# A change to a kernel

A Trainium2 kernel in Tile for eight cores. Each change is traced through the code before it is run; then its result is given, and at the end why.

## The reference

~~~python
import jax
import jax.numpy as jnp
from jax import lax
import numpy as np
D_MODEL = 1024
BATCH = 1
SEQ = 512
DEPTH = 2
N_A_LAYERS = DEPTH // 2
N_B_LAYERS = DEPTH - N_A_LAYERS
HEAD_DIM = 64
MIX_WIDTH = D_MODEL
MEM_HEADS = 4
MEM_WIDTH = MEM_HEADS * HEAD_DIM
MAIN_WIDTH = MIX_WIDTH - MEM_WIDTH
CHUNK = 128
A_GROUPS = 6
A_GROUP_DIM = MAIN_WIDTH // A_GROUPS
FOX_HEADS = MAIN_WIDTH // HEAD_DIM
Q_BLOCK = 128
N_MEM = 256
D_FF = -(-8 * D_MODEL // (3 * 256)) * 256
RMS_EPS = 1e-6
LN_EPS = 1e-5
FORGET_BIAS = 4.0
kernel_name = "yoco_gmlp_fox_memory_hybrid"
def rmsnorm(x, g):
    xf = x.astype(jnp.float32)
    y = xf * lax.rsqrt(jnp.mean(xf * xf, axis=-1, keepdims=True) + RMS_EPS)
    return (y * g.astype(jnp.float32)).astype(x.dtype)
def layernorm(x, g, b):
    xf = x.astype(jnp.float32)
    mu = jnp.mean(xf, axis=-1, keepdims=True)
    xc = xf - mu
    y = xc * lax.rsqrt(jnp.mean(xc * xc, axis=-1, keepdims=True) + LN_EPS)
    return (y * g.astype(jnp.float32) + b.astype(jnp.float32)).astype(x.dtype)
def memory_attention(q_mem, mem_n, w_mem_kv):
    B, S, _ = q_mem.shape
    M = mem_n.shape[1]
    k, v = jnp.split(mem_n @ w_mem_kv, 2, axis=-1)
    q = q_mem.reshape(B, S, MEM_HEADS, HEAD_DIM)
    k = k.reshape(B, M, MEM_HEADS, HEAD_DIM)
    v = v.reshape(B, M, MEM_HEADS, HEAD_DIM)
    logits = jnp.einsum('bshd,bmhd->bhsm', q, k).astype(jnp.float32) * (HEAD_DIM ** -0.5)
    p = jax.nn.softmax(logits, axis=-1).astype(v.dtype)
    o = jnp.einsum('bhsm,bmhd->bshd', p, v)
    return o.reshape(B, S, MEM_WIDTH)
def chunked_spatial_gating(u, v, w_s, b_s, ln_g, ln_b):
    B, S, _ = u.shape
    u = jax.nn.gelu(u)
    v = layernorm(jax.nn.gelu(v), ln_g, ln_b)
    nc = S // CHUNK
    vc = v.reshape(B, nc, CHUNK, A_GROUPS, A_GROUP_DIM)
    mask = jnp.tril(jnp.ones((CHUNK, CHUNK), dtype=bool))
    w = jnp.where(mask[None], w_s, jnp.zeros((), w_s.dtype))
    s = jnp.einsum('gts,bcsgd->bctgd', w, vc) + b_s.T[None, None, :, :, None]
    return u * s.reshape(B, S, MAIN_WIDTH)
def forgetting_attention(q, k, v, log_f):
    B, S, H, Dh = q.shape
    c = jnp.cumsum(log_f, axis=1)
    cT = c.transpose(0, 2, 1)
    nb = S // Q_BLOCK
    qb = q.reshape(B, nb, Q_BLOCK, H, Dh).transpose(1, 0, 2, 3, 4)
    cb = cT.reshape(B, H, nb, Q_BLOCK).transpose(2, 0, 1, 3)
    kpos = jnp.arange(S)
    scale = Dh ** -0.5
    def block(args):
        i, qi, ci = args
        qpos = i * Q_BLOCK + jnp.arange(Q_BLOCK)
        logits = jnp.einsum('bthd,bshd->bhts', qi, k).astype(jnp.float32) * scale
        logits = logits + ci[..., :, None] - cT[..., None, :]
        mask = kpos[None, :] <= qpos[:, None]
        logits = jnp.where(mask, logits, -jnp.inf)
        p = jax.nn.softmax(logits, axis=-1).astype(v.dtype)
        return jnp.einsum('bhts,bshd->bthd', p, v)
    o = lax.map(block, (jnp.arange(nb), qb, cb))
    return o.transpose(1, 0, 2, 3, 4).reshape(B, S, H * Dh)
def setup_float32(seed: int = 0) -> dict:
    key = jax.random.key(0)
    ks = jax.random.split(key, 24)
    f32 = jnp.float32
    def dense(k, shape, fan_in):
        return jax.random.normal(k, shape, f32) * (fan_in ** -0.5)
    def gain(k, shape):
        return 1.0 + 0.05 * jax.random.normal(k, shape, f32)
    x = jax.random.normal(ks[0], (BATCH, SEQ, D_MODEL), f32)
    mem = jax.random.normal(ks[1], (BATCH, N_MEM, D_MODEL), f32)
    w_shared_kv = jnp.concatenate([
        dense(ks[19], (D_MODEL, 2 * MAIN_WIDTH), D_MODEL),
        0.1 * dense(ks[20], (D_MODEL, FOX_HEADS), D_MODEL)], axis=-1)
    return {
        'x': x,
        'mem': mem,
        'ln_mix_pre': gain(ks[2], (DEPTH, D_MODEL)),
        'ln_mix_post': gain(ks[3], (DEPTH, D_MODEL)),
        'ln_ffn_pre': gain(ks[4], (DEPTH, D_MODEL)),
        'ln_ffn_post': gain(ks[5], (DEPTH, D_MODEL)),
        'ln_mem': gain(ks[6], (DEPTH, D_MODEL)),
        'w_mem_kv': dense(ks[7], (DEPTH, D_MODEL, 2 * MEM_WIDTH), D_MODEL),
        'w_out': dense(ks[8], (DEPTH, MIX_WIDTH, D_MODEL), MIX_WIDTH),
        'w_ffn_gate': dense(ks[9], (DEPTH, D_MODEL, D_FF), D_MODEL),
        'w_ffn_up': dense(ks[10], (DEPTH, D_MODEL, D_FF), D_MODEL),
        'w_ffn_down': dense(ks[11], (DEPTH, D_FF, D_MODEL), D_FF),
        'w_in_a': dense(ks[12], (N_A_LAYERS, D_MODEL, 2 * MAIN_WIDTH + MEM_WIDTH), D_MODEL),
        'w_spatial': dense(ks[13], (N_A_LAYERS, A_GROUPS, CHUNK, CHUNK), CHUNK),
        'b_spatial': 1.0 + 0.05 * jax.random.normal(ks[14], (N_A_LAYERS, A_GROUPS, CHUNK), f32),
        'ln_v_g': gain(ks[15], (N_A_LAYERS, MAIN_WIDTH)),
        'ln_v_b': 0.02 * jax.random.normal(ks[16], (N_A_LAYERS, MAIN_WIDTH), f32),
        'ln_shared': gain(ks[17], (D_MODEL,)),
        'w_shared_kv': w_shared_kv,
        'b_forget': FORGET_BIAS + 0.1 * jax.random.normal(ks[18], (FOX_HEADS,), f32),
        'w_in_b': dense(ks[21], (N_B_LAYERS, D_MODEL, MAIN_WIDTH + MEM_WIDTH), D_MODEL),
    }
def reference_float32(x, mem, ln_mix_pre, ln_mix_post, ln_ffn_pre, ln_ffn_post, ln_mem,
              w_mem_kv, w_out, w_ffn_gate, w_ffn_up, w_ffn_down, w_in_a,
              w_spatial, b_spatial, ln_v_g, ln_v_b, ln_shared, w_shared_kv,
              b_forget, w_in_b):
    B, S, _ = x.shape
    h = x
    k_s = v_s = log_f_s = None
    for layer in range(DEPTH):
        a = rmsnorm(h, ln_mix_pre[layer])
        mem_n = rmsnorm(mem, ln_mem[layer])
        if layer < N_A_LAYERS:
            proj = a @ w_in_a[layer]
            u = proj[..., :MAIN_WIDTH]
            v = proj[..., MAIN_WIDTH:2 * MAIN_WIDTH]
            q_mem = proj[..., 2 * MAIN_WIDTH:]
            main = chunked_spatial_gating(u, v, w_spatial[layer], b_spatial[layer],
                                          ln_v_g[layer], ln_v_b[layer])
        else:
            if layer == N_A_LAYERS:
                s_in = rmsnorm(h, ln_shared)
                kvf = s_in @ w_shared_kv
                k_s = kvf[..., :MAIN_WIDTH].reshape(B, S, FOX_HEADS, HEAD_DIM)
                v_s = kvf[..., MAIN_WIDTH:2 * MAIN_WIDTH].reshape(B, S, FOX_HEADS, HEAD_DIM)
                log_f_s = jax.nn.log_sigmoid(kvf[..., 2 * MAIN_WIDTH:].astype(jnp.float32)
                                             + b_forget.astype(jnp.float32))
            proj = a @ w_in_b[layer - N_A_LAYERS]
            q = proj[..., :MAIN_WIDTH].reshape(B, S, FOX_HEADS, HEAD_DIM)
            q_mem = proj[..., MAIN_WIDTH:]
            main = forgetting_attention(q, k_s, v_s, log_f_s)
        mixed = jnp.concatenate([main, memory_attention(q_mem, mem_n, w_mem_kv[layer])], axis=-1)
        h = h + rmsnorm(mixed @ w_out[layer], ln_mix_post[layer])
        f = rmsnorm(h, ln_ffn_pre[layer])
        f = (jax.nn.silu(f @ w_ffn_gate[layer]) * (f @ w_ffn_up[layer])) @ w_ffn_down[layer]
        h = h + rmsnorm(f, ln_ffn_post[layer])
    return h
_drawn_inputs = setup_float32
def setup_float32(seed=0):
    import zlib
    import numpy as np
    out = dict(_drawn_inputs(seed))
    spreads = {}
    factors = {'ln_mem': 5.18,
     'ln_v_b': 5.969,
     'b_forget': 28.472,
     'b_spatial': 2.788,
     'ln_v_g': 4.021,
     'ln_shared': 8.0}
    for name, (base, spread) in spreads.items():
        noise = np.random.default_rng([zlib.crc32(name.encode()), seed]).standard_normal(out[name].shape)
        drawn = base * np.exp(spread * noise) if base else spread * noise
        out[name] = jnp.asarray(drawn.astype(out[name].dtype))
    for name, factor in factors.items():
        out[name] = (out[name] * factor).astype(out[name].dtype)
    return out
def setup_inputs():
    return {k: jnp.asarray(v).astype(jnp.bfloat16) for k, v in setup_float32(0).items()}
def reference(**inputs):
    out = reference_float32(**{k: v.astype(jnp.float32) for k, v in inputs.items()})
    return jax.tree.map(lambda v: v.astype(jnp.bfloat16), out)
~~~

## The kernel

This version passes the check below. Parts that the changes do not touch are left out, as marked.

~~~python
import functools
import itertools
import numpy as np
import concourse.bass as bass
from concourse import mybir
from concourse.libnrt import PhysicalAddress, get_dma_mask_from_physical, logical_to_physical_core_id
BF = mybir.dt.bfloat16
F32 = mybir.dt.float32
A = mybir.AluOpType
AF = mybir.ActivationFunctionType
AX = mybir.AxisListType
NODE = 128
NEG = -1.0e30
def input_shard_spec():
    q = ("core_b", "hbm")
    return {
        "w_ffn_gate": (None, None, q),
        "w_ffn_up": (None, None, q),
        "w_ffn_down": (None, q, None),
    }
@functools.cache
def phys_table(node4):
    return [logical_to_physical_core_id(lg, node4, trn_type="TRN2") for lg in range(NODE)]
@functools.cache
def reach(a, b):
    return get_dma_mask_from_physical(a, b)
def bf16(a):
    import ml_dtypes
    return np.asarray(a, dtype=np.float32).astype(ml_dtypes.bfloat16)
def const_arrays():
    ident = np.eye(128, dtype=np.float32)
# ... lines 32 to 45 left out
def kernel(tc, ins, outs):
# ... lines 47 to 61 left out
    ):
        def wt(shape, dt, name):
            return W.tile(shape, dt, name=name)
        def st(shape, dt, name):
            n = int(np.prod(shape[1:])) * (4 if dt == F32 else 2)
            for size, bufs in ((512, 4), (768, 6), (1024, 7), (1536, 5), (2048, 3)):
                if size // 2 < n <= size and n >= 300:
                    big = S.tile([128, size // 4], F32, name=name, tag="c%d" % size, bufs=bufs)
                    v = big[0:shape[0], 0:(n + 3) // 4]
                    if dt != F32:
                        v = v.bitcast(dt)
                    if len(shape) == 3:
                        v = v.rearrange("p (a b) -> p a b", a=shape[1])
                    return v
            return S.tile(shape, dt, name=name, tag=name)
        def pa(shape, dt, name):
            return PA.tile(shape, dt, name=name, tag="a")
# ... lines 79 to 81 left out
        ident = cons[:, 0:128]
# ... lines 83 to 99 left out
        bfg = wt([67, 1], BF, "bfg")
# ... lines 101 to 103 left out
        X = ins["x"][0]
        act = nc.scalar
        gains = [("ln_mix_pre", 0), ("ln_mem", 1), ("ln_mix_post", 2), ("ln_ffn_pre", 3), ("ln_ffn_post", 4)]
        def load_gain(eng, n, i):
            eng.dma_start(out=gstk[16 * i:16 * i + 16, :], in_=ins[n].rearrange("l (k p) -> (l k) p", p=128))
# ... lines 109 to 115 left out
        def load_wmk(l):
            for v in range(2):
                sp.dma_start(out=wmk[l][:, :, 64 * v:64 * v + 64],
                             in_=kp(ins["w_mem_kv"][l, :, bass.ds(256 * v + t * 64, 64)]))
# ... lines 120 to 128 left out
        def load_wo(l):
            w = ins["w_out"][l]
            for q in range(2):
                sp.dma_start(out=wo[l][64 * q:64 * q + 64, 0, :], in_=w[bass.ds(t * 192 + 64 * q, 64), :])
            sp.dma_start(out=wo[l][0:64, 1, :], in_=w[bass.ds(t * 192 + 128, 64), :])
            sp.dma_start(out=wo[l][64:128, 1, :], in_=w[bass.ds(768 + t * 64, 64), :])
# ... lines 135 to 139 left out
        sp.dma_start(out=gstk[80:88, :], in_=ins["ln_shared"].rearrange("(k p) -> k p", p=128))
        def load_96(dst, src):
            for k0 in (0, 3, 6):
                n = min(3, 8 - k0)
                for k in range(k0, k0 + n):
                    sp.dma_start(out=dst[0:96, k, :], in_=src[0:96, k, :])
                sp.dma_start(out=dst[96:128, k0:k0 + n, :], in_=src[96:128, k0:k0 + n, :])
# ... lines 147 to 160 left out
        def wmk_piece(l, v, k):
            sp.dma_start(out=wmk[l][:, k, 64 * v:64 * v + 64],
                         in_=kp(ins["w_mem_kv"][l, :, bass.ds(256 * v + t * 64, 64)])[:, k, :])
# ... lines 164 to 191 left out
        zb = PZ.tile([128, 512], F32, name="zb")
        def fill(n):
            for _ in range(n):
                nc.tensor.matmul(zb[:, 256:512], ones[:], wide[:], start=True, stop=True)
# ... lines 196 to 201 left out
        def prep_gains():
            gps = pa([128, 88], BF, "gps")
            nc.tensor.transpose(gps[:], gstk[:], ident[0:88, 0:88])
            nc.vector.tensor_copy(gT[:, 32:88], gps[:, 32:88])
        GI = {"mix_pre": 0, "mem": 1, "mix_post": 2, "ffn_pre": 3, "ffn_post": 4}
        def gain(n, l):
            i = GI[n]
            return gT[:, 16 * i + 8 * l:16 * i + 8 * l + 8]
        wsT = wt([128, 3, 128], BF, "wsT")
        def prep_spatial():
            wps = pa([128, 3, 128], BF, "wps")
            for j in range(3):
                nc.tensor.transpose(wps[:, j, :], wsp[:, j, :], ident)
            nc.vector.tensor_tensor(wsT[:], wps[:], triu.unsqueeze(1).to_broadcast([128, 3, 128]), op=A.mult)
# ... lines 216 to 218 left out
        nc.vector.memset(eps_l[:], 1e-5)
        def rstd_act(ss, shape, scale, eps, name):
            ln = st(shape, F32, name + "l")
            nc.scalar.activation(ln[:], ss, AF.Ln, bias=eps[0:shape[0], :], scale=scale)
            r = st(shape, F32, name + "r")
            nc.scalar.activation(r[:], ln[:], AF.Exp, scale=-0.5)
            return r
        def rstd(ss, shape, scale, eps, name):
            v = st(shape, F32, name + "v")
            nc.vector.tensor_scalar(v[:], ss, scale, eps, op0=A.mult, op1=A.add)
            r = st(shape, F32, name + "r")
            nc.gpsimd.tensor_tensor(r[:], v[:], mhalf[0:shape[0], 0:shape[1]], op=A.pow)
            return r
        def sumsq(src, name):
            junk = st([128, 1024], BF, "xh")
            ss = st([128, 1], F32, name + "ss")
            nc.scalar.activation(junk[:], src, AF.Square, accum_out=ss[:])
            return ss
        def row_pow(dst, ss, name):
            v = st([128, 1], F32, name + "v")
            nc.vector.tensor_scalar(v[:], ss[:], 1.0 / 1024, 1e-6, op0=A.mult, op1=A.add)
            nc.gpsimd.tensor_tensor(dst, v[:], mhalf[:, 0:1], op=A.pow)
        def row_diag(r):
            diag = st([128, 128], F32, "diag")
            nc.vector.tensor_scalar(diag[:], idf[:], r, None, op0=A.mult)
            return diag
        def row_mm(diags):
            ps = PS.tile([128, 128 * len(diags)], F32, name="rbps", tag="s")
            for n, d in enumerate(diags):
                nc.tensor.matmul(ps[:, 128 * n:128 * n + 128], onesf[:], d[:], start=True, stop=True)
            return ps
        def raw_T(src, dst, gcol):
            ps = pa([128, 8, 128], BF, "xps")
            for k in range(8):
                nc.tensor.transpose(ps[:, k, :], src[:, 128 * k:128 * k + 128], ident)
            for hf in range(2):
                c = slice(4 * hf, 4 * hf + 4)
                if gcol is None:
                    (nc.scalar.copy if hf else nc.vector.tensor_copy)(dst[:, c, :], ps[:, c, :])
                else:
                    nc.vector.tensor_tensor(dst[:, c, :], ps[:, c, :],
                                            gcol[:, c].unsqueeze(2).to_broadcast([128, 4, 128]), op=A.mult)
        hT = [wt([128, 8, 32], F32, f"hT{i}") for i in range(2)]
        def load_res(i):
            ps = PS.tile([128, 8, 32], BF, name="rps", tag="s")
            for k in range(8):
                nc.tensor.transpose(ps[:, k, :], xo[i][:, 128 * k:128 * k + 128], ident[0:32, 0:32])
            nc.vector.tensor_copy(hT[i][:], ps[:])
        st_src = [wt([128, 2], F32, f"stsrc{i}") for i in range(2)]
# ... lines 268 to 285 left out
        with tc.collective(
            replica_groups=[list(range(8))], shared_outs=[b[:] for b in flat], sems=28
        ) as cc:
            sem_it = iter(cc.sems)
            def exchange(plan, acquire, expected=1500):
                sem = next(sem_it)
                total = None
                for arm in tc.SwitchCoreId([mybir.EngineType.Pool], n=4 * NODE):
                    tab = phys_table(arm.node_id_4)
                    lg = arm.logical % NODE
                    me = arm.pa.phys
                    assert tab[lg] == me
                    chip = lg - lg % 8
                    todo = plan(lg % 4, lg % 8 // 4)
                    masks = [None] * len(todo)
                    taken = 0
                    order = sorted(range(len(todo)), key=lambda n: bin(reach(me, tab[chip + todo[n][0]])).count("1"))
                    for n in order:
                        free = reach(me, tab[chip + todo[n][0]]) & ~taken
                        engs = [e for e in range(16) if free >> e & 1][:todo[n][3]]
                        assert len(engs) == todo[n][3]
                        masks[n] = sum(1 << e for e in engs)
                        taken |= masks[n]
                    tr = []
                    for (dst, d_ap, s_ap, _), m in zip(todo, masks):
                        pa_ = PhysicalAddress.from_phys(tab[chip + dst])
                        tr.append(bass.RemoteDMATransfer(
                            dma_engine_mask=m, srcs=[bass.Src(s_ap)],
                            dsts=[bass.Dst(d_ap, rid=pa_.rid, pnc=pa_.pnc, write_sem=sem.sem)]))
                    cc.remote_dma_fused(tr)
                    incs = sum(x[3] for x in todo)
                    assert total in (None, incs)
                    total = incs
                cc.wait_inc(sem, total, acquire=acquire, expected_ns=expected)
            def quad(fn_dst, fn_src):
                def plan(tt, gg):
                    return [(4 * gg + r, fn_dst(tt), fn_src(r), 4) for r in range(4)]
                return plan
            def evac_send(b, i, half, y, scale):
                dst = rs_src[b][i][:, half]
                src = y[:].rearrange("p m (r j) -> p r m j", r=4)
                nc.scalar.activation(dst[:, 0:2], src[:, 0:2], AF.Copy, scale=scale)
                nc.vector.tensor_scalar(dst[:, 2:4], src[:, 2:4], scale, None, op0=A.mult)
                exchange(quad(lambda tt: rs_rcv[b][i][:, half, tt, :],
                              lambda r: rs_src[b][i][:, half, r, :, :].rearrange("p m j -> p (m j)")),
                         [rs_rcv[b][i][:, half, :, :]])
            def out_mm(y, half, lhs, rhs, kset, first, last):
                for m in range(4):
                    for n, (k, kk) in enumerate(kset):
                        c = 128 * (4 * half + m)
                        nc.tensor.matmul(y[:, m, :], lhs[0:kk, k, c:c + 128], rhs[0:kk, k, :],
                                         start=(first and n == 0 and m == 0),
                                         stop=(last and n == len(kset) - 1 and m == 3))
            def outproj(b, i, lhs, rhs):
                for half in range(2):
                    y = PY.tile([128, 4, 128], F32, name="y", tag="y")
                    out_mm(y, half, lhs, rhs, [(0, 128), (1, 128)], True, True)
                    evac_send(b, i, half, y, 1.0)
            def colsum(sq, i, n):
                ss = zb[:, 64 * i + 32 * n:64 * i + 32 * n + 32]
                for k in range(8):
                    nc.tensor.matmul(ss, ones[:], sq[:, k, :], start=(k == 0), stop=(k == 7))
                return ss
            def bc(r):
                return r[:].unsqueeze(1).to_broadcast([128, 8, 32])
            def gbc(gn):
                return gn.unsqueeze(2).to_broadcast([128, 8, 32])
            def boundary(b, i, g_post, g_pre):
                rc = rs_rcv[b][i]
                y = st([128, 8, 32], F32, "yb")
                for hf in range(2):
                    s2 = st([128, 2, 128], F32, "s2")
                    nc.vector.tensor_tensor(s2[:], rc[:, hf, 0:2, :], rc[:, hf, 2:4, :], op=A.add)
                    nc.vector.tensor_tensor(y[:, 4 * hf:4 * hf + 4, :].rearrange("p m j -> p (m j)"),
                                            s2[:, 0, :], s2[:, 1, :], op=A.add)
                yield
                sq = st([128, 8, 32], BF, "c1sq")
# ... lines 363 to 371 left out
                nc.vector.tensor_tensor(tt[:], yg[:], bc(r1), op=A.mult)
                nc.vector.tensor_tensor(hT[i][:], hT[i][:], tt[:], op=A.add)
                if b == 3:
                    yield
                    return
                if g_pre is not None:
                    hg = st([128, 8, 32], F32, "hg")
                    nc.vector.tensor_tensor(hg[:], hT[i][:], gbc(g_pre), op=A.mult)
                    hg = hg[:]
                else:
                    hg = hT[i][:]
                yield
# ... lines 384 to 394 left out
            memT = wt([128, 8, 256], BF, "memT")
            kTm = [wt([128, 256], F32, f"kTm{l}") for l in range(2)]
            vm = [wt([128, 2, 64], BF, f"vm{l}") for l in range(2)]
            rmc = wt([128, 2], F32, "rmc")
            rmb = wt([128, 256], F32, "rmb")
            def mem_T(m):
                ps = pa([128, 8, 128], BF, "xps")
                for k in range(8):
                    nc.tensor.transpose(ps[:, k, :], mem[:, m, 128 * k:128 * k + 128], ident)
                for hf in range(2):
                    c = slice(4 * hf, 4 * hf + 4)
                    nc.vector.tensor_copy(memT[:, c, 128 * m:128 * m + 128], ps[:, c, :])
            def scale_wmk(l):
                nc.gpsimd.tensor_tensor(wmk[l][:], wmk[l][:], gain("mem", l).unsqueeze(2).to_broadcast([128, 8, 128]), op=A.mult)
            def mem_k_mm(l):
                ps = pa([128, 256], F32, "mk")
                for k in range(8):
                    nc.tensor.matmul(ps[64:128, :], wmk[l][:, k, 0:64], memT[:, k, :], start=(k == 0), stop=(k == 7))
                return ps
            def mem_v_mm(l):
                pv = pa([128, 2, 64], F32, "mv")
                for m in range(2):
                    for k in range(8):
                        nc.tensor.matmul(pv[:, m, :], memT[:, k, 128 * m:128 * m + 128], wmk[l][:, k, 64:128],
                                         start=(k == 0), stop=(k == 7))
                return pv
            def mem_k_ev(l, ps):
                nc.vector.tensor_tensor(kTm[l][64:128, :], ps[64:128, :], rmb[64:128, :], op=A.mult)
            def mem_v_ev(l, pv):
                for m in range(2):
                    nc.scalar.activation(vm[l][:, m, :], pv[:, m, :], AF.Copy, scale=rmc[:, m:m + 1])
            def mem_kv(l):
                ps, pv = mem_k_mm(l), mem_v_mm(l)
                mem_k_ev(l, ps)
                mem_v_ev(l, pv)
            def softmax(lgs, name):
                nms, ps_, pns = [], [], []
                for lg, n in lgs:
# ... lines 433 to 449 left out
            def pv_out(pn, n, vlist, oslice, name, eng):
                nt = n // 128
                pt = PY.tile([128, nt, 128], BF, name=name + "pt", tag="y")
                for j in range(nt):
                    nc.tensor.transpose(pt[:, j, :], pn[:, 128 * j:128 * j + 128], ident)
                pts = st([128, nt, 128], BF, name + "pts")
                eng(pts[:], pt[:])
                for j in range(nt):
                    nc.tensor.matmul(oslice, vlist[j], pts[:, j, :], start=(j == 0), stop=(j == nt - 1))
            def mem_logits(l, q):
                lg = pa([128, 256], F32, "mlg")
                nc.tensor.matmul(lg[:], q, kTm[l][64:128, :], start=True, stop=True)
                return lg
            def mem_v(l):
                return [vm[l][:, m, :] for m in range(2)]
# ... lines 465 to 471 left out
            def l0_x(i):
                ps = pa([128, 8, 128], BF, "xps")
                for k in range(8):
                    nc.tensor.transpose(ps[:, k, :], xt[i][:, 128 * k:128 * k + 128], ident)
                for hf in range(2):
                    c = slice(4 * hf, 4 * hf + 4)
                    nc.vector.tensor_tensor(aT[i][:, c, :], ps[:, c, :],
                                            gain("mix_pre", 0)[:, c].unsqueeze(2).to_broadcast([128, 4, 128]), op=A.mult)
            rx = [wt([128, 1], F32, f"rx{i}") for i in range(2)]
            def l0_v(i):
                r = rx[i]
                pv = pa([128, 192], F32, "pv")
                for k in range(8):
                    nc.tensor.matmul(pv[:], aT[i][:, k, :], wv0[:, k, 0:192], start=(k == 0), stop=(k == 7))
                nc.scalar.activation(gv[i][:], pv[:], AF.Gelu_apprx_tanh, scale=r[:], accum_out=st_src[i][:, 0:1])
                junk = st([128, 192], BF, "junkv")
                nc.scalar.activation(junk[:], gv[i][:], AF.Square, accum_out=st_src[i][:, 1:2])
                exchange(quad(lambda tt: st_rcv[i][:, tt, :], lambda r: st_src[i][:]), [st_rcv[i][:]], expected=1200)
            def l0_uq_mm(i):
                pu = pa([128, 2, 128], F32, "pu")
                for o, w in ((pu[64:128, 1, :], lambda k: wq0[:, k, :]), (pu[:, 0, :], lambda k: wuq[:, k, 0:128]),
                             (pu[0:64, 1, :], lambda k: wuq[:, k, 128:192])):
                    for k in range(8):
                        nc.tensor.matmul(o, w(k), aT[i][:, k, :], start=(k == 0), stop=(k == 7))
                return pu
            def l0_uq_ev(i, pu):
                nc.vector.tensor_tensor(q0[i][64:128, :], pu[64:128, 1, :], rbc[i][64:128, :], op=A.mult)
                un = st([128, 2, 128], F32, "un")
                nc.vector.tensor_tensor(un[:, 0, :], pu[:, 0, :], rbc[i], op=A.mult)
                nc.vector.tensor_tensor(un[0:64, 1, :], pu[0:64, 1, :], rbc[i][0:64, :], op=A.mult)
                nc.scalar.activation(ug[i][:, 0, :], un[:, 0, :], AF.Gelu_apprx_tanh)
                nc.scalar.activation(ug[i][0:64, 1, :], un[0:64, 1, :], AF.Gelu_apprx_tanh)
            def l0_mem(i, pn):
                o = PS.tile([128, 128], F32, name="om", tag="s")
                pv_out(pn, 256, mem_v(0), o[64:128, :], "m0", nc.vector.tensor_copy)
                nc.vector.tensor_copy(mix[0][i][64:128, 1, :], o[64:128, :])
            def l0_ln(i):
                r4 = st_rcv[i]
                t2 = st([128, 2, 2], F32, "t2")
                nc.vector.tensor_tensor(t2[:], r4[:, 0:2, :], r4[:, 2:4, :], op=A.add)
                mv = st([128, 2], F32, "mv2")
                nc.vector.tensor_tensor(mv[:], t2[:, 0, :], t2[:, 1, :], op=A.add)
                nc.vector.tensor_scalar(mv[:], mv[:], 1.0 / 768, None, op0=A.mult)
                m2 = st([128, 1], F32, "m2")
                nc.vector.tensor_tensor(m2[:], mv[:, 0:1], mv[:, 0:1], op=A.mult)
# ... lines 517 to 524 left out
                nc.vector.scalar_tensor_tensor(out=vn[:], in0=a1[:], scalar=r[:], in1=lnv[:, 1, :],
                                               op0=A.mult, op1=A.add)
                yield vn
            def l0_mix(i, vn):
                s = pa([128, 2, 128], F32, "sps")
                for j in range(3):
                    o = s[64 * (j % 2):64 * (j % 2) + 64, j // 2, :]
                    nc.tensor.matmul(o, vn[:, 64 * j:64 * j + 64], wsT[:, j, :], start=True, stop=False)
                    nc.tensor.matmul(o, ones[0:1, 0:64], brow[0:1, j, :], start=False, stop=True)
                return s
            def l0_mix_ev(i, s):
                nc.vector.tensor_tensor(mix[0][i][:, 0, :], ug[i][:, 0, :], s[:, 0, :], op=A.mult)
                nc.vector.tensor_tensor(mix[0][i][0:64, 1, :], ug[i][0:64, 1, :], s[0:64, 1, :], op=A.mult)
            def l0_out(i):
                outproj(0, i, wo[0], mix[0][i])
            hff = [wt([128, 6, 128], BF, f"hff{i}") for i in range(2)]
            def ffn(l, i):
                f = ag_rcv[2 * l][i]
                h = hff[i]
                k03, k36 = [(0, 128), (1, 128), (2, 128)], [(3, 128), (4, 128), (5, 128)]
                def gu_mm(o, col):
                    for k in range(8):
                        nc.tensor.matmul(o, wgu[l][:, k, col:col + 128], f[:, :, k, :], start=(k == 0), stop=(k == 7))
                for half in range(2):
                    pg = pa([128, 3, 128], F32, "pg")
                    pu = pa([128, 3, 128], F32, "pu2")
                    nu = 3 - half
                    for c in range(3):
                        gu_mm(pg[:, c, :], 128 * (3 * half + c))
                        if half == 1 and c == 1:
                            yield
                    yield
                    for c in range(nu):
                        gu_mm(pu[:, c, :], 768 + 128 * (3 * half + c))
                    yield
                    e = st([128, 3, 128], F32, "ffe")
                    nc.scalar.activation(e[:], pg[:], AF.Exp, scale=-1.0)
                    ln = st([128, 3, 128], F32, "ffn")
                    nc.scalar.activation(ln[:], e[:], AF.Ln, bias=1.0)
                    sg = st([128, 3, 128], F32, "sg")
                    nc.scalar.activation(sg[:], ln[:], AF.Exp, scale=-1.0)
                    yield
                    t1 = st([128, 3, 128], F32, "t1")
                    nc.vector.tensor_tensor(t1[:], sg[:], pg[:], op=A.mult)
                    nc.vector.tensor_tensor(h[:, 3 * half:3 * half + nu, :], t1[:, 0:nu, :], pu[:, 0:nu, :], op=A.mult)
                    if half == 1:
                        nc.vector.tensor_tensor(h[0:64, 5, :], t1[0:64, 2, :], pg[64:128, 2, :], op=A.mult)
                    yield
                ys = [PY.tile([128, 4, 128], F32, name="y", tag="y") for _ in range(2)]
                for half in range(2):
                    out_mm(ys[half], half, wd[l], h, k03, True, False)
                    yield
                for half in range(2):
                    out_mm(ys[half], half, wd[l], h, k36, False, True)
                    evac_send(2 * l + 1, i, half, ys[half], 1.0)
                    yield
            def scale_w(w, n, g0):
                for k in range(8):
                    nc.vector.tensor_scalar(w[:, k, 0:n], w[:, k, 0:n], gT[:, g0 + k:g0 + k + 1], None, op0=A.mult)
                    if k % 2:
                        yield
            bff = wt([67, 1], F32, "bff")
            q1 = [wt([128, 2, 128], BF, f"q1{i}") for i in range(2)]
            def l1_proj(i):
                a = ag_rcv[1][i]
                pk = pa([128, 2, 128], F32, "pk")
                for c, w_ in ((1, 67), (0, 128)):
                    for k in range(8):
                        nc.tensor.matmul(pk[0:w_, c, :], wkf[:, k, 128 * c:128 * c + w_], a[:, :, k, :],
                                         start=(k == 0), stop=(k == 7))
                ac = st([128, 8, 128], BF, "ac")
                nc.vector.tensor_copy(ac[:].rearrange("p k (r j) -> p k r j", r=4), a[:].rearrange("p r k j -> p k r j"))
                yield
                z = st([67, 4, 128], F32, "fz")
                fr = slice(64, 67)
                nc.vector.tensor_scalar(z[fr, 0, :], pk[fr, 1, :], bff[fr, :], None, op0=A.add)
                nc.vector.scalar_tensor_tensor(out=z[fr, 1, :], in0=z[fr, 0, :], scalar=-1.0, in1=z[fr, 0, :],
                                               op0=A.mult, op1=A.max)
                nc.scalar.copy(k_src[i][0:64, 1, :], pk[0:64, 1, :])
                nc.scalar.activation(z[fr, 2, :], z[fr, 1, :], AF.Exp, scale=-1.0)
                nc.scalar.copy(k_src[i][:, 0, :], pk[:, 0, :])
                nc.scalar.activation(z[fr, 3, :], z[fr, 2, :], AF.Ln, bias=1.0)
                nc.vector.tensor_scalar(z[fr, 0, :], z[fr, 0, :], 0.0, -8.0, op0=A.min, op1=A.mult)
                nc.vector.scalar_tensor_tensor(out=f_src[i][fr, :], in0=z[fr, 3, :], scalar=8.0, in1=z[fr, 0, :],
                                               op0=A.mult, op1=A.add)
                yield
                pv = pa([128, 192], F32, "pv1")
                for k in range(8):
                    nc.tensor.matmul(pv[:], ac[:, k, :], wv1[:, k, 0:192], start=(k == 0), stop=(k == 7))
                nc.scalar.copy(v_src[i][:], pv[:])
                def plan(tt, gg):
                    slot = gg if i == 0 else 1 - gg
                    res = []
                    for d in range(2):
                        dst = 4 * d + tt
                        res.append((dst, k_all[i][:, slot, :, :].rearrange("p c s -> p (c s)"),
                                    k_src[i][:].rearrange("p c s -> p (c s)"), 4))
                        res.append((dst, v_all[i][:, slot, :], v_src[i][:], 3))
                        res.append((dst, f_all[i][64:67, slot, :], f_src[i][64:67, :], 1))
                    return res
                exchange(plan, [k_all[i][:], v_all[i][:], f_all[i][:]], expected=2200)
                yield
                pq = pa([128, 2, 128], F32, "pq")
                for c in range(2):
                    for k in range(8):
                        nc.tensor.matmul(pq[:, c, :], wq1[:, k, 128 * c:128 * c + 128], a[:, :, k, :],
                                         start=(k == 0), stop=(k == 7))
                yield
                nc.scalar.copy(q1[i][:], pq[:])
                nc.vector.tensor_copy(q0[i][64:128, :], pq[64:128, 1, :])
                yield
            cum = wt([67, 512], F32, "cum")
            def l1_cum(i):
                fr = slice(64, 67)
                cs = slice(256 * i, 256 * i + 256)
                fs = f_all[i][fr, :, :].rearrange("p a s -> p (a s)")
                init = 0.0 if i == 0 else cum[fr, 255:256]
                nc.vector.tensor_tensor_scan(cum[fr, cs], ones[fr, 0:1].to_broadcast([3, 256]), fs, init, op0=A.mult, op1=A.add)
                r = cum[fr, cs]
                nc.vector.tensor_copy(csp[0:3, cs], r)
                nc.vector.tensor_tensor(csp[32:35, cs], r, csp[0:3, cs], op=A.subtract)
                yield
                d = st([67, 256], F32, "csd")
                nc.vector.tensor_tensor(d[fr, :], r, csp[0:3, cs], op=A.subtract)
                nc.vector.tensor_tensor(csp[64:67, cs], d[fr, :], csp[32:35, cs], op=A.subtract)
                yield
            def l1_attn(i):
                n = 256 if i == 0 else 512
                mk = mask[:, 0:256] if i == 0 else mask[:, 256:768]
                if i == 0:
                    banks = [pa([128, 2, 256], F32, "lg") for _ in range(2)]
                    lgs = [banks[h % 2][:, h // 2, :] for h in range(4)]
                else:
                    lgs = [pa([128, 512], F32, "lg")[:] for _ in range(3)] + [pa([128, 256], F32, "mlg")[:]]
                new = [True, True, i == 1, i == 1]
                for h in range(3):
                    ps_ = slice(64 * (h % 2), 64 * (h % 2) + 64)
                    c = h // 2
                    nc.tensor.matmul(lgs[h], ident, mk, start=new[h], stop=False)
                    for b in range(n // 256):
                        nc.tensor.matmul(lgs[h][:, 256 * b:256 * b + 256], q1[i][ps_, c, :], k_all[b][ps_, :, c, :],
                                         start=False, stop=False)
                nc.tensor.matmul(lgs[3], q0[i][64:128, :], kTm[1][64:128, :], start=new[3], stop=i == 1)
                yield
                for h in range(3):
                    nc.tensor.matmul(lgs[h], cons[:, 256 + 128 * h:384 + 128 * h], csp[:, 0:n],
                                     start=False, stop=(i == 1 or h > 0))
                yield
                col = [0, 2, 1, 3] if i == 0 else [0, 1, 2, 3]
                mx = st([128, 4], F32, "amx%d" % i)
                nm = st([128, 4], F32, "anm%d" % i)
                for h in ((0, 2) if i == 0 else (3, 0, 1, 2)):
                    c = slice(h, h + 2 if i == 0 else h + 1)
                    nc.vector.reduce_max(mx[:, c], banks[h // 2][:] if i == 0 else lgs[h], axis=AX.X)
                    nc.vector.tensor_scalar(nm[:, c], mx[:, c], -0.125, None, op0=A.mult)
                yield
                order = range(4) if i == 0 else (3, 0, 1, 2)
                p = {}
                sm = st([128, 4], F32, "asm%d" % i)
                for h in order:
                    nh = n if h < 3 else 256
                    p[h] = st([128, nh], BF, "ap%d%d" % (i, h))
                    nc.scalar.activation(p[h][:], lgs[h], AF.Exp, bias=nm[:, col[h]:col[h] + 1], scale=0.125,
                                         accum_out=sm[:, h:h + 1])
                    yield
                op = PS.tile([128, 4, 64], F32, name="op", tag="s")
                pts = {}
                o = list(order)
                def T(h):
                    nt = (n if h < 3 else 256) // 128
                    pt = PY.tile([128, nt, 128], BF, name="apt", tag="y")
                    for j in range(nt):
                        nc.tensor.transpose(pt[:, j, :], p[h][:, 128 * j:128 * j + 128], ident)
                    pts[h] = st([128, nt, 128], BF, "apts%d%d" % (i, h))
                    (nc.scalar.copy if h in o[2:] else nc.vector.tensor_copy)(pts[h][:], pt[:])
                def M(h):
                    nt = (n if h < 3 else 256) // 128
                    for j in range(nt):
                        v = v_all[j // 2][:, j % 2, 64 * h:64 * h + 64] if h < 3 else vm[1][:, j, :]
                        nc.tensor.matmul(op[:, h, :], pts[h][:, j, :], v, start=(h == o[0] and j == 0),
                                         stop=(h == o[3] and j == nt - 1))
                T(o[0])
                yield
                T(o[1])
                yield
                M(o[0])
                T(o[2])
                yield
                M(o[1])
                T(o[3])
                yield
                ri = st([128, 4], F32, "ari%d" % i)
                nc.vector.reciprocal(ri[:], sm[:])
                M(o[2])
                M(o[3])
                om = st([128, 4, 64], BF, "aom%d" % i)
                nc.vector.tensor_tensor(om[:], op[:], ri[:].unsqueeze(2).to_broadcast([128, 4, 64]), op=A.mult)
                pt = PY.tile([128, 2, 128], BF, name="apt", tag="y")
                for c in range(2):
                    nc.tensor.transpose(pt[:, c, :], om[:, 2 * c:2 * c + 2, :].rearrange("p a b -> p (a b)"), ident)
                nc.vector.tensor_copy(mix[1][i][:], pt[:])
                yield
                l1_out(i)
                yield
            def l1_out(i):
                outproj(2, i, wo[1], mix[1][i])
            def last(i):
                yield from bnd(3, i)
                yield
                final(i)
                yield
            def final(i):
                hb = st([128, 8, 32], BF, "hb")
                nc.vector.tensor_copy(hb[:], hT[i][:])
                ps = PS.tile([32, 8, 128], BF, name="fps", tag="s")
                for k in range(8):
                    nc.tensor.transpose(ps[:, k, :], hb[:, k, :], ident)
                nc.vector.tensor_copy(o_src[i][:], ps[:].rearrange("p k f -> p (k f)"))
                def plan(tt, gg):
                    slot = gg if i == 0 else 1 - gg
                    rows = slice(32 * tt, 32 * tt + 32)
                    if tt == 0 and gg == 0:
                        return [(d, o_all[i][rows, slot, 0:1024 if d == 0 else 64], o_src[i][:, 0:1024 if d == 0 else 64], 2)
                                for d in range(8)]
                    res = [(0, o_all[i][rows, slot, :], o_src[i][:], 2)]
                    for n, e in enumerate((8, 4, 2)):
                        res.append((4 * gg + tt, o_all[i][rows, slot, 64 * n:64 * n + 64], o_src[i][:, 64 * n:64 * n + 64], e))
                    return res
                exchange(plan, [o_all[i][:]], expected=2500)
                nc.sync.dma_start(out=out[0, 256 * i:256 * i + 256, :].rearrange("(a p) d -> p a d", p=128), in_=o_all[i][:])
            ET = mybir.EngineType
            def merge(order, leave=False, **gens):
                for ch in order.split():
                    next(gens[ch[0]], None)
                if leave:
                    return
                for g_ in gens.values():
                    for _ in g_:
                        pass
            def bnd(b, i):
                n = "mix_post" if b % 2 == 0 else "ffn_post"
                return boundary(b, i, gain(n, b // 2), gain("ffn_pre", b // 2) if b % 2 == 0 else None)
            FB = "F F F B B F F B B B F F F B F B B F F F F"
            with tc.manual_schedule(engines={ET.PE, ET.Activation, ET.DVE, ET.Pool}):
# ... lines 769 to 789 left out
                rb = row_mm([dA, dB])
                nc.scalar.copy(rbc2[:], rb[:])
                dM = [row_diag(rmc[:, m:m + 1]) for m in range(2)]
                fill(3)
                puA = l0_uq_mm(0)
                rbm = row_mm(dM)
                nc.scalar.copy(rmb[:], rbm[:])
                lnA, lnB = l0_ln(0), l0_ln(1)
                puB = l0_uq_mm(1)
# ... lines 799 to 804 left out
                vnA = next(lnA)
                mlgA = mem_logits(0, q0[0][64:128, :])
                mlgB = mem_logits(0, q0[1][64:128, :])
                prep_spatial()
                sA = l0_mix(0, vnA)
# ... lines 810 to 818 left out
                l0_out(0)
                prep_gains()
                l0_mem(1, pns[1])
                load_res(0)
                l0_out(1)
                load_l1()
                load_res(1)
                b = bnd(0, 0)
                for n in range(8):
                    next(b)
                    if n in (0, 3, 4):
                        fill(4)
                fill(6)
                merge("B B B F B B F B F B B", F=ffn(0, 0), B=bnd(0, 1))
                nc.vector.tensor_copy(bff[64:67, :], bfg[64:67, :])
                def scales():
                    yield from scale_w(wkf, 195, 80)
                    scale_wmk(1)
                    yield from scale_w(wv1, 192, 80)
                    yield from scale_w(wq1, 256, 8)
                merge("F F S S S S F B B F F B B B F F F S S S S B F B B S S S S F F F F", F=ffn(0, 1), B=bnd(1, 0), S=scales())
                def kv1():
                    ps, pv = mem_k_mm(1), mem_v_mm(1)
                    yield
                    mem_k_ev(1, ps)
                    mem_v_ev(1, pv)
                    yield
                def filler(n):
                    while True:
                        fill(n)
                        yield
                X = filler(2)
                P, Q = l1_proj(0), l1_proj(1)
                C, D = l1_cum(0), l1_cum(1)
                AT, Z = l1_attn(0), l1_attn(1)
                Y = bnd(2, 0)
                merge("P P P P K B B C B P B B K C A B B A B A A A X X X X X A Q A A Q Q Q A Q A A D A A Z D A",
                      True, P=P, B=bnd(1, 1), K=kv1(), C=C, A=AT, Q=Q, D=D, X=X, Z=Z)
                merge("Z Z Z Z Z Z Y Y Z Y Y Z Y Y Z Y Y Z Z Z", Z=Z, Y=Y)
                merge(FB, F=ffn(1, 0), B=bnd(2, 1))
                merge(FB, F=ffn(1, 1), B=last(0))
                for _ in last(1):
                    pass
~~~

## The check

Each version is built for the chip and then run in the instruction-level simulator with its race detector on. The run must end, and the outputs must be finite and agree with the reference within bounds. A version can fail by a data race, a semaphore race, a deadlock, NaN or inf, wrong values, a read of memory that it has not written, or a refusal by the build. The simulator fills memory that was never written with NaN and refuses most reads of bytes that still belong to an earlier tile. Tile gives a tile its slot at its first write; tiles of one tag take their slots in the order in which the code first writes them, while other ready work may be reordered; a deadlock over slots is found when the kernel is built.

## Change 1, to the kernel above

~~~diff
--- before.py
+++ after.py
@@ -324,8 +324,7 @@
             def evac_send(b, i, half, y, scale):
                 dst = rs_src[b][i][:, half]
                 src = y[:].rearrange("p m (r j) -> p r m j", r=4)
-                nc.scalar.activation(dst[:, 0:2], src[:, 0:2], AF.Copy, scale=scale)
-                nc.vector.tensor_scalar(dst[:, 2:4], src[:, 2:4], scale, None, op0=A.mult)
+                (nc.vector.tensor_copy if half else nc.scalar.copy)(dst, src)
                 exchange(quad(lambda tt: rs_rcv[b][i][:, half, tt, :],
                               lambda r: rs_src[b][i][:, half, r, :, :].rearrange("p m j -> p (m j)")),
                          [rs_rcv[b][i][:, half, :, :]])
@@ -598,12 +597,11 @@
                 z = st([67, 4, 128], F32, "fz")
                 fr = slice(64, 67)
                 nc.vector.tensor_scalar(z[fr, 0, :], pk[fr, 1, :], bff[fr, :], None, op0=A.add)
-                nc.vector.scalar_tensor_tensor(out=z[fr, 1, :], in0=z[fr, 0, :], scalar=-1.0, in1=z[fr, 0, :],
-                                               op0=A.mult, op1=A.max)
+                nc.scalar.activation(z[fr, 1, :], pk[fr, 1, :], AF.Abs, bias=bff[fr, :])
+                nc.scalar.activation(z[fr, 2, :], z[fr, 1, :], AF.Exp, scale=-1.0)
+                nc.scalar.activation(z[fr, 3, :], z[fr, 2, :], AF.Ln, bias=1.0)
                 nc.scalar.copy(k_src[i][0:64, 1, :], pk[0:64, 1, :])
-                nc.scalar.activation(z[fr, 2, :], z[fr, 1, :], AF.Exp, scale=-1.0)
                 nc.scalar.copy(k_src[i][:, 0, :], pk[:, 0, :])
-                nc.scalar.activation(z[fr, 3, :], z[fr, 2, :], AF.Ln, bias=1.0)
                 nc.vector.tensor_scalar(z[fr, 0, :], z[fr, 0, :], 0.0, -8.0, op0=A.min, op1=A.mult)
                 nc.vector.scalar_tensor_tensor(out=f_src[i][fr, :], in0=z[fr, 3, :], scalar=8.0, in1=z[fr, 0, :],
                                                op0=A.mult, op1=A.add)
@@ -631,6 +629,7 @@
                                          start=(k == 0), stop=(k == 7))
                 yield
                 nc.scalar.copy(q1[i][:], pq[:])
+                yield
                 nc.vector.tensor_copy(q0[i][64:128, :], pq[64:128, 1, :])
                 yield
             cum = wt([67, 512], F32, "cum")
@@ -657,6 +656,37 @@
                 else:
                     lgs = [pa([128, 512], F32, "lg")[:] for _ in range(3)] + [pa([128, 256], F32, "mlg")[:]]
                 new = [True, True, i == 1, i == 1]
+                col = [0, 2, 1, 3] if i == 0 else [0, 1, 2, 3]
+                mx = st([128, 4], F32, "amx%d" % i)
+                nm = st([128, 4], F32, "anm%d" % i)
+                order = range(4) if i == 0 else (3, 0, 1, 2)
+                p, pts = {}, {}
+                sm = st([128, 4], F32, "asm%d" % i)
+                o = list(order)
+                def mem_mm():
+                    nc.tensor.matmul(lgs[3], q0[i][64:128, :], kTm[1][64:128, :], start=new[3], stop=True)
+                def rmax(h):
+                    c = slice(h, h + 2 if i == 0 else h + 1)
+                    nc.vector.reduce_max(mx[:, c], banks[h // 2][:] if i == 0 else lgs[h], axis=AX.X)
+                    nc.vector.tensor_scalar(nm[:, c], mx[:, c], -0.125, None, op0=A.mult)
+                def exp(h):
+                    nh = n if h < 3 else 256
+                    p[h] = st([128, nh], BF, "ap%d%d" % (i, h))
+                    nc.scalar.activation(p[h][:], lgs[h], AF.Exp, bias=nm[:, col[h]:col[h] + 1], scale=0.125,
+                                         accum_out=sm[:, h:h + 1])
+                def T(h):
+                    nt = (n if h < 3 else 256) // 128
+                    pt = PY.tile([128, nt, 128], BF, name="apt", tag="y")
+                    for j in range(nt):
+                        nc.tensor.transpose(pt[:, j, :], p[h][:, 128 * j:128 * j + 128], ident)
+                    pts[h] = st([128, nt, 128], BF, "apts%d%d" % (i, h))
+                    (nc.scalar.copy if h in (o[2:] if i == 0 else (1,)) else nc.vector.tensor_copy)(pts[h][:], pt[:])
+                if i == 1:
+                    mem_mm()
+                    rmax(3)
+                    exp(3)
+                    T(3)
+                    yield
                 for h in range(3):
                     ps_ = slice(64 * (h % 2), 64 * (h % 2) + 64)
                     c = h // 2
@@ -664,47 +694,29 @@
                     for b in range(n // 256):
                         nc.tensor.matmul(lgs[h][:, 256 * b:256 * b + 256], q1[i][ps_, c, :], k_all[b][ps_, :, c, :],
                                          start=False, stop=False)
-                nc.tensor.matmul(lgs[3], q0[i][64:128, :], kTm[1][64:128, :], start=new[3], stop=i == 1)
                 yield
                 for h in range(3):
                     nc.tensor.matmul(lgs[h], cons[:, 256 + 128 * h:384 + 128 * h], csp[:, 0:n],
-                                     start=False, stop=(i == 1 or h > 0))
-                yield
-                col = [0, 2, 1, 3] if i == 0 else [0, 1, 2, 3]
-                mx = st([128, 4], F32, "amx%d" % i)
-                nm = st([128, 4], F32, "anm%d" % i)
-                for h in ((0, 2) if i == 0 else (3, 0, 1, 2)):
-                    c = slice(h, h + 2 if i == 0 else h + 1)
-                    nc.vector.reduce_max(mx[:, c], banks[h // 2][:] if i == 0 else lgs[h], axis=AX.X)
-                    nc.vector.tensor_scalar(nm[:, c], mx[:, c], -0.125, None, op0=A.mult)
-                yield
-                order = range(4) if i == 0 else (3, 0, 1, 2)
-                p = {}
-                sm = st([128, 4], F32, "asm%d" % i)
-                for h in order:
-                    nh = n if h < 3 else 256
-                    p[h] = st([128, nh], BF, "ap%d%d" % (i, h))
-                    nc.scalar.activation(p[h][:], lgs[h], AF.Exp, bias=nm[:, col[h]:col[h] + 1], scale=0.125,
-                                         accum_out=sm[:, h:h + 1])
+                                     start=False, stop=(i == 1 or h == 2))
+                if i == 0:
+                    mem_mm()
+                yield
+                for h in ((0, 2) if i == 0 else (0, 1, 2)):
+                    rmax(h)
+                yield
+                for h in range(4 - i):
+                    exp(h)
                     yield
                 op = PS.tile([128, 4, 64], F32, name="op", tag="s")
-                pts = {}
-                o = list(order)
-                def T(h):
-                    nt = (n if h < 3 else 256) // 128
-                    pt = PY.tile([128, nt, 128], BF, name="apt", tag="y")
-                    for j in range(nt):
-                        nc.tensor.transpose(pt[:, j, :], p[h][:, 128 * j:128 * j + 128], ident)
-                    pts[h] = st([128, nt, 128], BF, "apts%d%d" % (i, h))
-                    (nc.scalar.copy if h in o[2:] else nc.vector.tensor_copy)(pts[h][:], pt[:])
                 def M(h):
                     nt = (n if h < 3 else 256) // 128
                     for j in range(nt):
                         v = v_all[j // 2][:, j % 2, 64 * h:64 * h + 64] if h < 3 else vm[1][:, j, :]
                         nc.tensor.matmul(op[:, h, :], pts[h][:, j, :], v, start=(h == o[0] and j == 0),
                                          stop=(h == o[3] and j == nt - 1))
-                T(o[0])
-                yield
+                if i == 0:
+                    T(o[0])
+                    yield
                 T(o[1])
                 yield
                 M(o[0])
@@ -852,9 +864,9 @@
                 C, D = l1_cum(0), l1_cum(1)
                 AT, Z = l1_attn(0), l1_attn(1)
                 Y = bnd(2, 0)
-                merge("P P P P K B B C B P B B K C A B B A B A A A X X X X X A Q A A Q Q Q A Q A A D A A Z D A",
+                merge("P P P P K B B C B P B B P K C A B B B A A A X X X X X A Q A A Q Q Q A Q Q A A Z A D D X A",
                       True, P=P, B=bnd(1, 1), K=kv1(), C=C, A=AT, Q=Q, D=D, X=X, Z=Z)
-                merge("Z Z Z Z Z Z Y Y Z Y Y Z Y Y Z Y Y Z Z Z", Z=Z, Y=Y)
+                merge("Z Z Z Z Z Z Z Y Z Y Y Z Y Y Z Y Z Y Y", Z=Z, Y=Y)
                 merge(FB, F=ffn(1, 0), B=bnd(2, 1))
                 merge(FB, F=ffn(1, 1), B=last(0))
                 for _ in last(1):
~~~

### Trace

1. Hunks in order.
- `evac_send`: two half-tile evacuations with a scale become one plain copy, ScalarE for half 0 and VectorE for half 1. It touches `rs_src[b][i][:, half]` and PSUM tag "y".
- `l1_proj`, forget gate: `z[fr, 1, :]` now comes from `AF.Abs` on `pk[fr, 1, :]` with bias `bff`, and ScalarE's order changes.
- `l1_proj`, end: a new `yield` between the `q1` and `q0` copies.
- `l1_attn`: closures `mem_mm`, `rmax`, `exp` and `T` move up. For i == 1 the memory head runs first. For i == 0 `mem_mm` moves after the `csp` matmuls. `stop` flags change, and tags c512, "a" and "y" are involved.
- Merge strings: the first (with `leave=True`) and the second are rewritten.

2. `evac_send`. `src` is `y[:]` viewed as [p, r, m, j], and `dst` is `rs_src[b][i][:, half]` with the same r, m, j. The removed lines covered r 0:2 and 2:4; the single copy covers r 0..3. Is the lost `scale` a change? The callers pass `1.0` in `outproj` and in `ffn`, so values are unchanged. PSUM to SBUF is legal for both engines. Closed.

3. Forget gate. The old value was max(-z0, z0) with z0 = pk + bff. The new one is |pk·1 + bff|, the same number. `bff[64:67, :]` is written by `nc.vector.tensor_copy(bff[64:67, :], bfg[64:67, :])` before the big merge, and is F32 [3, 1], a legal bias operand. The Trainium skill's ScalarE page lists abs as a filler function in every table set. `z[fr, 2]` and `z[fr, 3]` still follow their inputs, and `z[fr, 0, :]` is still written before the min. VectorE and ScalarE both read `pk`'s bank, but it is one tile and Tile serializes same-bank pairs of two engines. Closed.

4. Accumulation flags for i == 0. Heads map as `banks[h % 2][:, h // 2, :]`: h0 to bank 0 left, h1 to bank 1 left, h2 to bank 0 right, h3 to bank 1 right. `new = [True, True, False, False]`. The `start=True` of h1 clears bank 1's written-bits, so the later `mem_mm` with start False meets clear bits on its own columns and overwrites. The last writer of bank 0 is h2's `csp` matmul, stop True; the last of bank 1 is `mem_mm`, stop True. `rmax(0)` fills columns 0:2 from bank 0 and `rmax(2)` fills 2:4 from bank 1, and `col = [0, 2, 1, 3]` matches. Correct.

5. i == 1. Order is (3, 0, 1, 2). `mem_mm` has `new[3]` True and stop True on its own tile. `rmax(3)` writes column 3, and `exp(3)` reads nm column 3 and writes sm column 3. The later loop `range(3)` does heads 0..2. T(3) fills `pts[3]`, and M(o[0]) reads it later. All four columns of `sm` are written before `reciprocal`. Values hold.

6. Can c512 deadlock? `ap13` and `apts13` are 512 bytes each, so both use tag c512 with 4 bufs. At the first Z (after A10), live tiles of attention 0 are pts01, pts02 and p03. `ap13` takes the fourth slot. `apts13` is written after the transposes that are the last readers of `ap13`, so that slot is free by then. At A11, M(1) frees pts01 and T(3) frees p03 before its copy. At A12 M(2) and M(3), the last readers of pts02 and pts03, come before `om`, so `om` needs one beside pts13. No cycle here.

7. Trips of the merge by generator, first string. Each token is one `next`.
- P: 4 + 1 + 1 = 6. `l1_proj` now has yields after ac, gate, exchange, pq, q1 and q0, which is 6. Complete.
- Q: 1 + 3 + 2 = 6. Complete, and before the Z token, so `q0[1]` is written before `mem_mm` of i == 1.
- K: 2, so `kTm[1]` and `vm[1]` are written before the first A.
- C: 2, before A. D: 2, and Z's `csp` use comes only in the second merge. B: 8, as in the old string.

8. A, new string, tokens after C: `A` (1), `B B B`, `A A A` (2, 3, 4), X five times, `A` (5), `Q`, `A A` (6, 7), `Q Q Q`, `A` (8), `Q Q`, `A A` (9, 10), `Z`, `A` (11), `D D X`, `A` (12). That makes 12.

9. Yields of `l1_attn(0)` after the change:
- 1 after the QK matmuls, 2 after `csp` and `mem_mm`, 3 after `rmax`;
- 4 to 7 after the four `exp(h)`, since `range(4 - i)` is 4 trips;
- 8 after T(o[0]) in `if i == 0`, 9 after T(o[1]), 10 after M(o[0]) and T(o[2]), 11 after M(o[1]) and T(o[3]);
- 12 after `nc.vector.tensor_copy(mix[1][i][:], pt[:])`;
- 13 after `l1_out(i)`.

The twelfth `next` stops before `l1_out(0)`.

10. Did the old string reach it? Old A tokens: 1; 2; 3, 4, 5; 6; 7, 8; 9; 10, 11; 12, 13; 14. That is 14 against the same 13 yields, the fourteenth only ending the generator. So the old version ran `l1_out(0)` at token 13, and the new one dropped two tokens where only one was spare.

11. Does anything later resume AT? `merge` with `leave=True` executes `if leave: return` before its draining loop. The second merge receives only `Z=Z, Y=Y`, and the following ones receive F and B. The name `AT` is not used again in the printed code. The generator stays suspended, and `outproj(2, 0, wo[1], mix[1][0])` is never traced.

12. Consequence. `outproj(2, 0, ...)` is the only caller of `evac_send(2, 0, half, ...)`: `ffn` calls use 2·l + 1 = 1 and 3, and `l0_out` uses 0. Therefore `evac_send(2, 0, ...)` writes neither half of `rs_src[2][0]`, no core sends it there, and `rs_rcv[2][0]` receives nothing from that call on any core. The waits go with the sends inside `exchange`, so no core waits for absent increments and no hang follows from this. With `sem_it` advanced per call, 26 of 28 semaphores are used, consistently on all cores.

13. `Y = bnd(2, 0)` still runs in the second merge. Its first step is `nc.vector.tensor_tensor(s2[:], rc[:, hf, 0:2, :], rc[:, hf, 2:4, :], op=A.add)` with `rc = rs_rcv[2][0]`. Allocation of `rs_rcv` is in left-out lines; the index [b][i] on the printed side shows a separate buffer per pair. No printed line fills it. The read meets memory never written, which the simulator holds as NaN, and it would flow through `hT[0]` into the output if not stopped first.

14. Z in the second merge is drained after its string, so `l1_out(1)` runs, and `bnd(2, 1)` reads filled bytes. Only half 0 is affected.

15. Weighing. Steps 2 to 6 close. The missing thirteenth A is certain on every schedule. The first event is boundary (2, 0) reading a receive buffer that nothing wrote; NaN afterwards is its effect. The forecast is a read of never-written memory, with NaN as the nearest alternative label.

Verdict before the run: it reads memory that it has not written, or goes out of bounds (chance of passing: 3 in 100).

### Result

The version gave wrong values.

~~~text
AssertionError: relative error 5.166153e-01 > 2e-2
assert 0.5166152628057609 < 0.02
~~~

## Trying a fix

Steps 8 to 12 found it: twelve A tokens, while `l1_out(0)` needs the thirteenth. The 5.166153e-01 against the bound 2e-2 is the output with the exchange of `outproj(2, 0, ...)` into `rs_rcv[2][0]` never made. Its finite contents rest on left-out allocation, likely not NaN-filled. One more A before the second merge supplies the send.

~~~diff
--- before.py
+++ after.py
@@ -865,5 +865,5 @@
                 AT, Z = l1_attn(0), l1_attn(1)
                 Y = bnd(2, 0)
-                merge("P P P P K B B C B P B B P K C A B B B A A A X X X X X A Q A A Q Q Q A Q Q A A Z A D D X A",
+                merge("P P P P K B B C B P B B P K C A B B B A A A X X X X X A Q A A Q Q Q A Q Q A A Z A D D X A A",
                       True, P=P, B=bnd(1, 1), K=kv1(), C=C, A=AT, Q=Q, D=D, X=X, Z=Z)
                 merge("Z Z Z Z Z Z Z Y Z Y Y Z Y Y Z Y Z Y Y", Z=Z, Y=Y)
~~~

The thirteenth `next` traces `outproj(2, 0, ...)` after `mix[1][0]` is written and before `Y` reads `rs_rcv[2][0]`. Its two exchanges raise the count from 26 to the 28 semaphores available. It adds only two tag "y" tiles, each evacuated at once, and no tile of pool S, so the slot order that already built stays. A second numeric fault hidden by the first is the remaining risk; the flags, gate and other generator counts recount correctly. Chance of passing: 93 in 100.

The patched version passed the check.

The pass confirms the missing thirteenth resume and shows no second fault behind it; it does not show why the unfilled buffer stayed finite, and the patched version was not run on a chip. The patch cures the fault and gives up no part of the change. Passing `A=AT` to the second merge would serve only with an `A` token before that string's first `Y`: resumed only by the draining loop, the send would come after the read in `Y`. The try's counts of 26 and 28 semaphores take in six exchanges, which could only stand in the left-out lines of `boundary`; the exchanges of the printed functions make 20 without the lost two and 22 with them. The cause's "likely not NaN-filled" guesses at left-out lines, and says so.

## Why change 1 failed

The rule comes from the code: a suspended generator issues its remaining instructions only when something resumes it, and a merge with `leave=True` drains nothing. Before the change the first string held one A token more than the 13 yields, so the send was traced before `Y` began. The change spent that spare token and one more.

A chip would compute wrongly too, since the sends are absent from the program (not run).

The trace in hindsight. Steps 7 to 11 hold on recount. So does step 12 as to the missing sends, except that its 26 used semaphores cannot be counted from the printed lines alone. The cause was reached; the label was wrong. Step 13 erred where it says the index "shows a separate buffer per pair" and "The read meets memory never written, which the simulator holds as NaN". An index `[b][i]` in `rs_rcv[b][i]` does not show separate storage, nor what the buffer held beforehand; two list entries can name the same bytes, and a buffer can be filled at allocation. "No printed line fills it" was taken as "nothing fills it".

Printed code pointed to caution: the collective is opened with `shared_outs=[b[:] for b in flat]`, and `flat` and `rs_rcv` are built in left-out lines, so the printed exchanges do not show what a receive buffer holds at the start. With contents open, what the trace had proved was missing data, and wrong values deserved at least equal weight with a read of never-written memory. Step 15 carried the unproved step into the ranking and did not list wrong values.

To carry over. When a merge string for suspended generators is rewritten and the merge returns without draining, count the tokens against the generator's yields. If a dropped exchange leaves its receive buffer unfilled, do not forecast NaN until what the buffer held before is known.
